# A change to a kernel

A Trainium2 kernel in raw Bass for eight cores. Each change is traced through the code before it is run; then its result is given, and at the end why.

## The inputs

From the reference program:

~~~python
D_MODEL = 1024
BATCH = 1
SEQ = 1024
DEPTH = 1
GRID_W = 64
CTX_LEN = 256
N_MLA_HEADS = 8
MLA_Q_RANK = 256
MLA_KV_RANK = 128
MLA_NOPE_DIM = 64
MLA_ROPE_DIM = 32
MLA_QK_DIM = MLA_NOPE_DIM + MLA_ROPE_DIM
MLA_V_DIM = 64
N_GLA_HEADS = 4
GLA_DK = 64
GLA_DV = 128
GLA_GATE_RANK = 16
GLA_GATE_NORM = 16.0
GLA_CHUNK = 64
D_FF = 2816
MACARON_WEIGHT = 0.5
Q_BLOCK = 128
ROPE_BASE = 10000.0
EPS = 1e-6
N_MOD = 9
D_MLA_OUT = N_MLA_HEADS * MLA_V_DIM
D_GLA_OUT = N_GLA_HEADS * GLA_DV
D_MIX = D_MLA_OUT + D_GLA_OUT
IN_SPLITS = (MLA_Q_RANK, MLA_KV_RANK + MLA_ROPE_DIM, N_GLA_HEADS * GLA_DK, N_GLA_HEADS * GLA_DK,
             D_GLA_OUT, D_GLA_OUT, 2 * GLA_GATE_RANK)
D_IN = 256 + 160 + 256 + 256 + 512 + 512 + 32
kernel_name = "hybrid_mla_gla_macaron_dit_block"
_drawn_inputs = setup_inputs
def setup_inputs(seed: int = 0) -> dict:
    key = jax.random.key(seed)
    ks = jax.random.split(key, 24)
    f32 = jnp.float32
    nrm = lambda k, shape, s: jax.random.normal(k, shape, f32) * s
    L, D = DEPTH, D_MODEL
    return {
        "x": nrm(ks[0], (BATCH, SEQ, D), 1.0),
        "c": nrm(ks[1], (BATCH, D), 1.0),
        "ctx": nrm(ks[2], (BATCH, CTX_LEN, D), 1.0),
        "c_ctx": nrm(ks[3], (D,), 1.0),
        "w_ada": nrm(ks[4], (L, D, N_MOD * D), 0.5 * D ** -0.5),
        "b_ada": nrm(ks[5], (L, N_MOD * D), 0.02),
        "norm_pre": 1.0 + nrm(ks[6], (L, 3, D), 0.05),
        "norm_post": 1.0 + nrm(ks[7], (L, 3, D), 0.05),
        "ffn1_w_in": nrm(ks[8], (L, D, 2 * D_FF), D ** -0.5),
        "ffn1_w_out": nrm(ks[9], (L, D_FF, D), D_FF ** -0.5),
        "ffn2_w_in": nrm(ks[10], (L, D, 2 * D_FF), D ** -0.5),
        "ffn2_w_out": nrm(ks[11], (L, D_FF, D), D_FF ** -0.5),
        "w_in": nrm(ks[12], (L, D, D_IN), D ** -0.5),
        "mla_q_norm": 1.0 + nrm(ks[13], (L, MLA_Q_RANK), 0.05),
        "mla_w_qb": nrm(ks[14], (L, MLA_Q_RANK, N_MLA_HEADS * MLA_QK_DIM), MLA_Q_RANK ** -0.5),
        "mla_kv_norm": 1.0 + nrm(ks[15], (L, MLA_KV_RANK), 0.05),
        "mla_w_kvb": nrm(ks[16], (L, MLA_KV_RANK, N_MLA_HEADS * (MLA_NOPE_DIM + MLA_V_DIM)), MLA_KV_RANK ** -0.5),
        "gla_w_a_fwd": nrm(ks[17], (L, GLA_GATE_RANK, N_GLA_HEADS * GLA_DK), GLA_GATE_RANK ** -0.5),
        "gla_b_a_fwd": nrm(ks[18], (L, N_GLA_HEADS * GLA_DK), 0.1),
        "gla_w_a_bwd": nrm(ks[19], (L, GLA_GATE_RANK, N_GLA_HEADS * GLA_DK), GLA_GATE_RANK ** -0.5),
        "gla_b_a_bwd": nrm(ks[20], (L, N_GLA_HEADS * GLA_DK), 0.1),
        "gla_norm": 1.0 + nrm(ks[21], (L, GLA_DV), 0.05),
        "w_out": nrm(ks[22], (L, D_MIX, D), D_MIX ** -0.5),
    }
def setup_inputs(seed=0):
    import zlib
    import numpy as np
    out = dict(_drawn_inputs(seed))
    spreads = {}
    factors = {'norm_post': 2.913,
     'mla_q_norm': 8.0,
     'mla_kv_norm': 8.0,
     'gla_b_a_fwd': 6.474,
     'gla_b_a_bwd': 6.363,
     'gla_norm': 20.797}
    for name, (base, spread) in spreads.items():
        noise = np.random.default_rng([zlib.crc32(name.encode()), seed]).standard_normal(out[name].shape)
        drawn = base * np.exp(spread * noise) if base else spread * noise
        out[name] = __import__('jax').numpy.asarray(drawn.astype(out[name].dtype))
    for name, factor in factors.items():
        out[name] = (out[name] * factor).astype(out[name].dtype)
    return out
~~~

## The kernel

This version passes the check below. Parts that the changes do not touch are left out, as marked.

~~~python
from contextlib import ExitStack
import numpy as np
import concourse.bass as bass
from concourse import mybir
CORES = 8
P = 128
D = 1024
DK = D // P
LAT = 1024
CTX = 256
TOK = LAT + CTX
FF = 2816
FJ = FF // P
# ... lines 14 to 21 left out
BANK = 512
# ... lines 23 to 31 left out
CHUNKS = [(0, 512, 0), (512, 512, 0), (1024, 256, 1)]
SLOTS = [(1, 2, 3), (4, 5, 6, 7), (8, 9)]
PAIRS = FJ // 2
# ... lines 35 to 37 left out
    pe.matmul(acc, w[0], x[0], start=start, stop=False)
    pe.matmul(acc, w[0], x[1], start=False, stop=False)
    return pe.matmul(acc, w[1], x[0], start=False, stop=stop)
def flat(ap):
    return ap.rearrange("p a b -> p (a b)")
def build(nc, x_t, cond, cond_cols, w_shift, w_ada, b_ada, pre, post, f1_in, f1_out, f2_in, f2_out, w_ks, w_tm, w_ow,
          rope_wa, consts_d, mask_d, gnorm_d, w_qb, w_kvb, w_out, out):
    with ExitStack() as ctx:
        def sem(name):
            return ctx.enter_context(nc.semaphore(name))
# ... lines 48 to 50 left out
        def put(name, shape, dt, at=None):
# ... lines 52 to 73 left out
        rope = put("rope", [P, LAT], F32)
# ... lines 75 to 110 left out
        assert plan["at"] == kb(156)
        w2s = put("w2s", [P, 2, 2, P], F32, at=kb(196))
        u_op = nc.dram_tensor("u_op", [7, PAIRS, P, BANK], F32).ap()
        uc_h, uc_l = (nc.dram_tensor(n, [FJ, P, CTX], F32).ap() for n in ("uc_h", "uc_l"))
        w2_s = nc.dram_tensor("w2_s", [4, PAIRS, P, BANK], F32).ap()
# ... lines 116 to 123 stand in the diff
                          for n, at in (("yw_raw", 2), ("yu_raw", 6)))
        yc_hi, yc_lo = ([put(f"yc_{n}{i}", [P, D], F32R, at=kb(YC_AT[i] + at)) for i in range(YC_RING)]
                        for n, at in (("hi", 0), ("lo", 4)))
        yc_raw = [put(f"yc_raw{i}", [P, D], F32, at=kb(YC_AT[i] + 4)) for i in range(YC_RING)]
        ycu_hi, ycu_lo = ([put(f"ycu_{n}{i}", [P, CTX], F32R, at=kb(YC_AT[i] + at)) for i in range(YC_RING)]
# ... lines 129 to 135 left out
        xin = [put(f"xin{c}", [P, DK, w], F32, at=kb((56, 156, 156)[c])) for c, (_, w, _) in enumerate(CHUNKS)]
        sq_first = put("sq_first", [P, DK, BANK], F32, at=kb(40))
        h_tok = put("h_tok", [P, D], F32, at=kb(0))
        own = put("own", [P, D], F32, at=kb(4))
# ... lines 140 to 152 left out
        assert plan["at"] == kb(72)
        tm_raw = put("tm_raw", [P, DK, 3 * GATES], F32, at=kb(120))
        tm_lo = put("tm_lo", [P, DK, 3 * GATES], F32R, at=kb(120))
        assert plan["at"] == kb(144)
        ks_hi = put("ks_hi", [P, DK, 2 * P], F32R, at=kb(172))
# ... lines 158 to 164 stand in the diff
        kvx = put("kvx", [P, TOK], F32, at=kb(189))
        side = put("side", [P, TOK], F32)
        assert plan["at"] == kb(199)
# ... lines 168 to 246 left out
        cond_in, cond_silu, ada_mul, gains_done = (sem(n) for n in ("cond_in", "cond_silu", "ada_mul", "gains_done"))
        shift_mm, shift_out = sem("shift_mm"), sem("shift_out")
        ADA_A = 2 * DK
        UNITS = [(t, 1) for t in range(2 * DK, 5 * DK)] + [(t, 0) for t in range(2 * DK, 9 * DK)]
# ... lines 251 to 326 left out
        def ada_a_finish(dve):
            dve.wait_ge(ada_mul, ADA_A)
            ada_gains(dve, 1, 2, slice(0, 2), (0,), ())
            dve.wait_ge(gains_done, 1)
        class Norms:
            def __init__(self, n, room, steps, post_s, pre_s):
                self.room, self.steps, self.post_s, self.pre_s = room, steps, post_s, pre_s
                if self.posts():
                    self.added = sem(f"{n}_added")
                self.hi, self.lo, self.squared, self.summed, self.stat, self.rooted, self.scaled = (
                    sem(f"{n}_{x}") for x in ("hi", "lo", "squared", "summed", "stat", "rooted", "scaled"))
# ... lines 338 to 361 stand in the diff
            w = CHUNKS[q.steps[n][1]][1]
            norm_bank_claim(pe, q, n)
            pe.wait_ge(q.summed, (n + 1) * (DK - 1))
            pe.matmul(bank[:, norm_bank(q, n), 0:w], ones[:, :], norm_sq(q, n, 0)[:, 0:w], start=True,
                      stop=True).then_inc(q.stat, 1)
        def norm_sum(pe, q, n, k):
            w = CHUNKS[q.steps[n][1]][1]
            pe.wait_ge(q.squared, n * DK + k + 1)
            if k == 0:
                norm_bank_claim(pe, q, n)
            pe.matmul(bank[:, norm_bank(q, n), 0:w], ones[:, :], norm_sq(q, n, k)[:, 0:w], start=(k == 0),
                      stop=(k == DK - 1)).then_inc(q.stat, 1)
        def norm_square(act, q, n, k):
# ... lines 375 to 377 left out
            else:
                act.wait_ge(q.added, q.posts().index(c) * DK + k + 1)
# ... lines 380 to 397 left out
        def norm_high(act, q, c, k):
            _, w, which = CHUNKS[c]
            if k == 0:
                act.wait_ge(gains_done, q.pre_s + 2)
            act.wait_ge(q.scaled, q.steps.index(("pre", c)) * DK + k + 1)
            act.activation(a_hi[c][:, k], q.room.tmp[:, k % 2, 0:w], ACT.Identity,
                           bias=mods[:, 3 * q.pre_s, k, which:which + 1]).then_inc(q.hi, 1)
        def norm_scale(dve, q, n, k):
            kind, c = q.steps[n]
            _, w, which = CHUNKS[c]
            if k == 0:
                dve.wait_ge(q.rooted, n + 1)
# ... lines 410 to 414 left out
            dve.scalar_tensor_tensor(out=y if kind == "post" else q.room.tmp[:, k % 2, 0:w], in0=y,
                                     scalar=gain[:, k, which:which + 1], in1=q.room.rstd[:, n % 2, 0:w],
                                     op0=ALU.mult, op1=ALU.mult).then_inc(q.scaled, 1)
        def norm_low(dve, q, n, k):
            c = q.steps[n][1]
            _, w, which = CHUNKS[c]
            dve.wait_ge(q.hi, sum(x == "pre" for x, _ in q.steps[:n]) * DK + k + 1)
            dve.scalar_tensor_tensor(out=a_lo[c][:, k], in0=q.room.tmp[:, k % 2, 0:w],
                                     scalar=mods[:, 3 * q.pre_s, k, which:which + 1],
                                     in1=a_hi[c][:, k].bitcast(F32), op0=ALU.add,
                                     op1=ALU.subtract).then_inc(q.lo, 1)
# ... lines 426 to 432 stand in the diff
        NCH, N2_STEPS = len(CHUNKS), len(n2.steps)
        H = FJ
        NS, NE, NU = 9, 8, 7
        STEP_OF = (0, 1, 3, 4, 5, 6, 7)
# ... lines 437 to 440 left out
        B_LOWS = 3 * DK + 4
        x_in = [sem(f"x_in{p}") for p in range(3)]
        x_again = [(x_in[0], 2), (x_in[1], 1), (x_in[2], 2)]
# ... lines 444 to 446 left out
        s_comb, s_hi_s, s_lo_s, p_mm, p1_s, u_s, silu_s, uo_s, uh_s, ul_s, ut_s = (
            sem(n) for n in ("s_comb", "s_hi", "s_lo", "p_mm", "p1", "u_add", "silu", "u_done", "u_high", "u_low",
# ... lines 449 to 452 left out
        def steps_before(n):
            return PLAIN + NS * (n - 1) if n else 0
        def entry(n, e):
            return 4 + NE * (n - 1) + e if n else e
# ... lines 457 to 462 left out
        def x_load(sp, q):
# ... lines 464 to 466 left out
            t0 = 0 if q == 0 else BANK
# ... lines 468 to 671 left out
        def u_store(sp, n, b):
# ... lines 673 to 694 left out
            else:
                for x, src, dst in ((uh_s, uc_room.bitcast(F32), uc_h), (ul_s, v_block(4, v_r).bitcast(F32), uc_l)):
                    sp.wait_ge(x, pair + 1)
# ... lines 698 to 727 stand in the diff
                if n == 1:
                    act.wait_ge(b_lo_s, B_LOWS)
                else:
                    act.wait_ge(u_s, adds_before(n - 1) + 2)
                act.activation(p1_f[:, :], bank[:, 0], ACT.Copy).then_inc(p1_s, 1)
            def silu_plain(tile, h, steps):
                act.wait_ge(p_mm, steps)
                act.activation(v_block(BLOCKS.index((tile, h))), bank[:, PLAIN_BANK[tile + 2 * h]], ACT.Silu)\
                    .then_inc(silu_s, 1)
            def silu(n, b, adds):
                act.wait_ge(u_s, adds_before(n) + adds)
                act.activation(v_block(b), v_block(b), ACT.Silu).then_inc(silu_s, 1)
            def silu_ctx(n):
                act.wait_ge(p_mm, steps_before(n + 1) if n else 4)
# ... lines 742 to 763 left out
            for n in range(1, H):
# ... lines 765 to 788 left out
                if n + 1 < H:
                    s_high(act, n + 1, 2)
# ... lines 791 to 797 stand in the diff
            def plus(out, a, b):
                dve.tensor_tensor(out, a, bank[:, b], ALU.add).then_inc(u_s, 1)
            def place(n, b, own):
                if n % 2:
                    return own[:, :]
                rows_out(dve, b, n // 2)
                return v_block(b)
            def times(n, b, own, adds):
                if n % 2 == 0:
                    return
                dve.wait_ge(u_s, adds_before(n) + adds)
                dve.wait_ge(silu_s, 5 if n == 1 else 5 * (n // 2) + b + 1)
                dve.tensor_tensor(v_block(b), v_block(b), own[:, :], ALU.mult).then_inc(uo_s, 1)
            def times_ctx(n):
                dve.wait_ge(p_mm, steps_before(n + 1))
                dve.wait_ge(silu_s, 5 * (n // 2) + 5)
                dve.tensor_tensor(v_block(4), v_block(4), ctx_bank(), ALU.mult).then_inc(uo_s, 1)
            def c11(n):
                dve.wait_ge(p_mm, steps_before(n) + 2)
# ... lines 817 to 863 left out
            for n in range(1, H):
# ... lines 865 to 901 left out
                if n + 1 < H:
                    s_low(dve, n + 1, 2)
                if not value:
                    u_turn(dve, n, 1)
# ... lines 906 to 960 stand in the diff
        YL = 7 * PAIRS
        NY = YL + FJ
        W2_BEFORE = DK // 2
        w2_in = [*ada_a_in, *shift_in]
        u_in = [sem(f"u_in{i}") for i in range(4)]
        y_full = sem("y_full")
        W_SPLITS, U_SPLITS, P_STEPS, P1_COPIES, U_ADDS = entry(H, 0), B_LOWS, steps_before(H), H - 1, adds_before(H)
# ... lines 968 to 970 left out
        def y_read(eng, s):
            if s < YL:
                q, p = divmod(s, PAIRS)
                if p == PAIRS - 1:
                    eng.wait_ge(y_full, 4 * (q + 1))
                else:
                    eng.wait_ge(p_mm, P_STEPS + s + 1 - q)
            else:
                eng.wait_ge(p_mm, P_STEPS + s + 1 - 7)
# ... lines 980 to 1001 stand in the diff
            if s >= YL:
                t = s - YL
                sp.dma_start(yc_raw[t % YC_RING][:, :], f1_out[t]).then_inc(w2_in[s % 4], 16)
                for dst, src in ((ycu_hi, uc_h), (ycu_lo, uc_l)):
                    sp.dma_start(dst[t % YC_RING][:, :].bitcast(F32), src[t]).then_inc(u_in[s % 4], 16)
                return
            q, p = divmod(s, PAIRS)
            i = Y_ORDER[q]
            if i in W2_PART:
                a, h = W2_PART[i]
                src = f1_out[2 * p + a, :, h * BANK:(h + 1) * BANK]
            else:
                if p == 0:
                    sp.wait_ge(w2s_out, 16 * len(PIECES))
                src = w2_s[W2_SUM[i], p]
            sp.dma_start(yw_raw[s % Y_RING][:, :], src).then_inc(w2_in[s % 4], 16)
            sp.dma_start(yu_raw[s % Y_RING][:, :], u_op[i, p]).then_inc(u_in[s % 4], 16)
        def y_high(act, s):
# ... lines 1020 to 1026 left out
            act.wait_ge(u_in[s % 4], 16 * u_loads(s))
            act.activation(yu_hi[t][:, :], yu_raw[t][:, :], ACT.Copy).then_inc(b_hi_s, 1)
        def y_low(dve, s):
            dve.wait_ge(s_hi_s, W_SPLITS + s + 1)
            if s >= YL:
                t = (s - YL) % YC_RING
                dve.tensor_tensor(yc_lo[t][:, :], yc_raw[t][:, :], yc_hi[t][:, :].bitcast(F32), ALU.subtract)\
                    .then_inc(s_lo_s, 1)
                return
            t = s % Y_RING
            dve.tensor_tensor(yw_lo[t][:, :], yw_raw[t][:, :], yw_hi[t][:, :].bitcast(F32), ALU.subtract)\
                .then_inc(s_lo_s, 1)
            dve.wait_ge(b_hi_s, U_SPLITS + s + 1)
            dve.tensor_tensor(yu_lo[t][:, :], yu_raw[t][:, :], yu_hi[t][:, :].bitcast(F32), ALU.subtract)\
                .then_inc(b_lo_s, 1)
# ... lines 1042 to 1058 left out
        def y_latent(pe, s):
            q, p = divmod(s, PAIRS)
            t = s % Y_RING
            pe.wait_ge(s_lo_s, W_SPLITS + s + 1)
# ... lines 1063 to 1071 left out
            if p < PAIRS - 1:
                last.then_inc(p_mm, 1)
        def y_context(pe, s):
            j = s - YL
            t = j % YC_RING
            pe.wait_ge(s_lo_s, W_SPLITS + s + 1)
            pe.wait_ge(u_in[s % 4], 16 * u_loads(s))
            for m in range(DK):
                b = 4 + m // 2
# ... lines 1081 to 1088 stand in the diff
                              j == FJ - 1 and m % 2 == 1)
                if j == FJ - 1 and m % 2:
                    last.then_inc(b_full(("yc", b)), 1)
            if j < FJ - 1:
                last.then_inc(p_mm, 1)
        def y_product(pe, s):
            (y_latent if s < YL else y_context)(pe, s)
# ... lines 1096 to 1099 left out
        def y_add(dve, q, part=range(4)):
            def plus(out, a, b):
                dve.tensor_tensor(out, a, bank[:, b], ALU.add).then_inc(u_s, 1)
            for m in part:
                dve.wait_ge(y_full, 4 * q + m + 1)
                low, high = res[1][:, m], res[1][:, 4 + m]
                if q == 1:
                    dve.wait_ge(p1_s, P1_COPIES + m + 1)
                    plus(res[0][:, m], low, 4 + m)
                elif q == 2:
                    dve.wait_ge(u_s, U_ADDS + m + 1)
                    plus(low, low, m)
                elif q == 3:
                    dve.wait_ge(u_s, U_ADDS + 4 + m + 1)
                    plus(high, low, 4 + m)
                elif q == 4:
                    dve.wait_ge(u_s, U_ADDS + 8 + m + 1)
                    plus(res[0][:, 4 + m], high, m)
                elif q == 5:
                    dve.wait_ge(u_s, U_ADDS + 12 + m + 1)
                    plus(low, low, 4 + m)
                    plus(high, high, 4 + m)
                else:
                    dve.wait_ge(u_s, U_ADDS + 16 + 2 * m + 1)
                    plus(low, low, m)
        def y_ready(eng, c, k):
            if c == 2:
                freed(eng, ("yc", 4 + k // 2))
            else:
                eng.wait_ge(u_s, U_ADDS + ((k + 1 if k < 4 else 9 + k) if c == 0 else (25 + k if k < 4 else 10 + 2 * k)))
        CTX_TILE = LAT // P
        def chunk_of(t):
# ... lines 1132 to 1145 stand in the diff
            at(66, ("pa", (5, range(2))))
            at(69, ("pa", (5, range(2, 4))))
# ... lines 1148 to 1219 stand in the diff
        STEPS = (
            [("gT", 0), ("zo", 0), ("tm", 0), ("kT", 0), ("ld", 0), ("ld", 1), ("tm", 1), ("lv", 0), ("ld", 2), ("G", 0),
             ("tm", 2), ("lv", 1), ("ld", 3), ("tm", 3), ("lv", 2), ("ld", 4)] +
            [("z", 1), ("z", 2), ("lv", 3), ("ld", 5), ("z", 3), ("R", 0), ("tm", 4)] + many("E", 1, 2, 3) +
# ... lines 1224 to 1227 left out
            many("V", 0, 1) + [("s", 0)] + many("V", 2, 3) + [("max", 0), ("exp", 0), ("S", 2)] + many("V", 4, 5) +
            [("s", 1)] + many("V", 6, 7) + [("max", 1), ("exp", 1)] + many("V", 8, 9) + [("K", 1), ("t", 0), ("o", 0)] +
            [x for h in range(2, HEADS) for x in [("s", h), ("max", h)] +
             ([("K", h // 2 + 1), ("exp", h), ("pv", h - 2), ("t", h - 1)] if h % 2 and h < HEADS - 1 else
# ... lines 1232 to 1238 stand in the diff
            had[b] += 1
        six = 0
        for kind, i in MIX + STEPS:
# ... lines 1242 to 1267 left out
        for kind, i in STEPS:
# ... lines 1269 to 1280 left out
        def full(eng, name):
            b, n = turns[name]
            eng.wait_ge(bank_full[b], n + 1)
            return bank[:, b]
# ... lines 1285 to 1291 left out
        def kq_bank(name, c):
            t0 = CTX if name == "side" and c == 2 else 0
# ... lines 1294 to 1315 left out
        wq_in, wkv_in, mask_in, rope_in, gnorm_in = (sem(f"{n}_in") for n in ("wq", "wkv", "mask", "rope", "gnorm"))
        ow_hi_s, ks_lo_s, ow_lo_s, ow_mm, tm_hi_s, tm_lo_s, ga_out, own_ones, own_out, qa_scaled, gate_out = (
# ... lines 1318 to 1334 left out
        KS_LOADS, LOADS = 4, 20
# ... lines 1336 to 1377 left out
        def raw_load(sp, l):
            if l == 0:
# ... lines 1380 to 1386 stand in the diff
        def second_sync(sp):
# ... lines 1388 to 1418 stand in the diff
            sp.dma_start(wq_raw[:, :, :], w_qb).then_inc(wq_in, 16)
            full(sp, ("gk", 7))
# ... lines 1421 to 1452 left out
        def second_tensor(pe):
# ... lines 1454 to 1460 left out
            def kq(c, m, k):
                name, w = ("kv", "side")[m], CHUNKS[c][1]
                if k == 0 and not (m and c == 2):
                    claim(pe, (name, c))
                acc = kq_bank(name, c)
                if c == 0 and m == 0 and k == 0:
                    pe.wait_ge(ks_lo_s, KS_LOADS)
                if c == 2:
                    pe.wait_ge(n2.lo, 2 * DK + k + 1)
                elif k == 0:
                    pe.wait_ge(n2.lo, DK * (c + 1))
                x = slice(m * P, (m + 1) * P)
                last = split3(pe, acc, (ks_hi[:, k, x], ks_lo[:, k, x]), (a_hi[c][:, k], a_lo[c][:, k]),
                              k == 0 and (c < 2 or m == 0), k == DK - 1 and (c < 2 or m == 1))
                if k == DK - 1:
                    last.then_inc(b_full((name, c)), 1)
            def own_col(r):
# ... lines 1478 to 1574 left out
            def kvs(c):
                t0, w, _ = CHUNKS[c]
# ... lines 1577 to 1656 left out
            def mT(_):
                acc = flat(wide_claim(pe, ("mT", 0)))
                for name in (("pv", HEADS - 1), ("pv", HEADS - 2), ("o", 0)):
                    freed(pe, name)
# ... lines 1661 to 1670 stand in the diff
            for kind, i in MIX + STEPS:
                do.get(kind, skip)(i)
            assert wide % 2 == 0
# ... lines 1674 to 1730 left out
        def second_scalar(act):
            def copy(dst, src):
                return act.activation(dst, src, ACT.Copy)
            def root(name, width):
# ... lines 1735 to 1746 left out
            def kv(c):
                t0, w, _ = CHUNKS[c]
                full(act, ("side" if c == 2 else "kv", c))
                copy(kvx[:, t0:t0 + w], kq_bank("kv", c)).then_inc(b_free(("kv", c)), 1)
            def side_(c):
                t0, w, _ = CHUNKS[c]
                full(act, ("side", c))
                copy(side[0:2 * GRANK, t0:t0 + w], kq_bank("side", c)[0:2 * GRANK]).then_inc(ga_out, 1)
            def oa(_):
# ... lines 1756 to 1760 left out
            def og(_):
# ... lines 1762 to 1764 left out
            def ts(k):
# ... lines 1766 to 1768 left out
                landed, loads = tm_in[k % TM_IN]
# ... lines 1770 to 1789 left out
            def ld(l):
# ... lines 1791 to 1813 left out
            def kvs(c):
                t0, w, _ = CHUNKS[c]
# ... lines 1816 to 1881 left out
            def row(i):
                if i == 0:
                    freed(act, ("o", 0))
                for half in range(2):
                    src = full(act, ("row", i, half))
                    dst = rows[:, i] if i < 3 else row_last[:, :]
# ... lines 1888 to 1913 left out
            do = {"gT": gT, "kT": kT, "zo": zo_, "tm": tm,
                  "ld": ld, "g1": lambda i: g1_high(0, HALVES[i:i + 1]), "qd": qd, "z": z, "E": E, "T": T, "kvs": kvs, "wq": wq, "wkv": wkv, "qT": qT, "kvn": kvn,
                  "q": q, "rot": rot, "V": V, "K": K, "exp": exp, "t": t_, "o": o, "row": row, "mT": mT, "wo": wo}
            def own_high(r):
                hi, _, src = split_of(KS_LOADS + r)
                act.wait_ge(raw_in[(KS_LOADS + r) % RAW], 16 * ((KS_LOADS + r) // RAW + 1))
                if r >= OW_SLOTS:
                    own_read(act, r - OW_SLOTS)
                copy(hi, src).then_inc(ow_hi_s, 1)
# ... lines 1923 to 1930 stand in the diff
            act.preload_act_table_set(EXP_LN)
            for kind, i in MIX:
                mix_do.get(kind, skip)(i)
# ... lines 1934 to 1983 left out
        def minus_on(dve):
            def minus(dst, src, hi):
                return dve.tensor_tensor(dst, src, hi.bitcast(F32), ALU.subtract)
            def own_low(r):
# ... lines 1988 to 1991 left out
        def second_vector(dve, minus, own_low):
            def side_(c):
                t0, w, _ = CHUNKS[c]
# ... lines 1995 to 1998 left out
                dst = side[r, t0:t0 + w]
                if c == 2:
                    dve.tensor_copy(dst, src[r, 0:w]).then_inc(b_free(("side", c)), 1)
# ... lines 2002 to 2005 left out
                dve.tensor_tensor(dst, dst, src[r, 0:w], ALU.add).then_inc(b_free(("side", c)), 1)
            def oa(_):
                freed(dve, ("oa", 0))
                dve.tensor_scalar(q_a, q_a, stat("qa"), None, ALU.mult).then_inc(qa_scaled, 1)
            def ts(k):
# ... lines 2011 to 2025 left out
            def ld(l):
# ... lines 2027 to 2196 left out
                dve.scalar_tensor_tensor(out=mix[:, x], in0=src[:, VD:2 * VD], scalar=stat("sum", h), in1=mix[:, x],
                                         op0=ALU.mult, op1=ALU.add).then_inc(b_free(("pv", h)), 1)
# ... lines 2199 to 2212 left out
            def evacuate(b):
# ... lines 2214 to 2216 left out
            def scaled_(x):
                n, k = x
                if n2.steps[n][0] == "post":
# ... lines 2220 to 2222 left out
                    if k == DK - 1:
                        norm_add(dve, n2, n, k)
                else:
                    if k >= 2:
# ... lines 2227 to 2234 stand in the diff
            for kind, i in MIX:
                mix_do.get(kind, skip)(i)
            for kind, i in STEPS:
                do.get(kind, skip)(i)
# ... lines 2239 to 2288 left out
            dve.scalar_tensor_tensor(out=h_tok[:, :], in0=tmp[:, :], scalar=stat("y2"), in1=h_tok[:, :], op0=ALU.mult,
                                     op1=ALU.add).then_inc(own_sum, 1)
        def second_pool(pool):
            pool.wait_ge(p_mm, steps_before(H))
            for l in range(KS_LOADS):
                hi, lo, src = split_of(l)
# ... lines 2295 to 2303 stand in the diff
            full(pool, ("side", 2))
            pool.memset(keep[:, :], 1.0).then_inc(filled, 1)
# ... lines 2306 to 2309 left out
            pool.wait_ge(n2.scaled, N2_STEPS * DK)
# ... lines 2311 to 2398 left out
        def _(dve):
# ... lines 2400 to 2412 left out
            minus, own_low = minus_on(dve)
# ... lines 2414 to 2434 left out
    at = np.cumsum([0, QRANK, KVRANK, ROPE, GATES, GATES, GH * GDV, GH * GDV, 2 * GRANK])
# ... lines 2436 to 2458 left out
        order = (np.arange(LAT) + core * P) % LAT
        own = {"x_t": np.concatenate([x[0][order], ctx[0]]).T.reshape(DK, P, TOK).transpose(1, 0, 2)}
# ... lines 2461 to 2492 left out
~~~

## The check

Each version is built for the chip and then run in the instruction-level simulator with its race detector on. The run must end, and the outputs must be finite and agree with the reference within bounds. A version can fail by a data race, a semaphore race, a deadlock, NaN or inf, wrong values, a read of memory that it has not written, or a refusal by the build. The simulator fills memory that was never written with NaN and refuses most reads of bytes that still belong to an earlier tile. The race detector takes semaphore waits and drains, with what follows from them, as order. Queue order serves between TensorE's matmuls and transposes, except in the row-tile case below; on another engine it does not order a compute instruction's write after an earlier compute instruction's read, whatever the distance. It also counts as data races, when nothing orders them, two engines on one PSUM bank and 32-partition quadrant, reads included; two matmuls from different row tiles of one tiling mode into one bank and quadrant; and two Pool instructions in which different Q7 cores both read or both write the same 16 partitions, the cores being counted from each operand's start partition. A wait on an engine's compute instruction covers its earlier compute instructions. Most reads of SBUF or PSUM bytes last written under another tensor's name are refused, padding included.

## Change 1, to the kernel above

~~~diff
--- before.py
+++ after.py
@@ -116,8 +116,8 @@
         res = [put(f"res{c}", [P, DK, w], F32, at=kb((0, 16, 32)[c])) for c, (_, w, _) in enumerate(CHUNKS)]
         a_hi = [put(f"a_hi{c}", [P, DK, w], F32R, at=kb((40, 72, 104)[c])) for c, (_, w, _) in enumerate(CHUNKS)]
         a_lo = [put(f"a_lo{c}", [P, DK, w], F32R, at=kb((56, 88, 112)[c])) for c, (_, w, _) in enumerate(CHUNKS)]
-        Y_RING, YC_RING = 5, 4
-        Y_AT, YC_AT = (104, 112, 120, 128, 136), (124, 134, 104, 114)
+        Y_RING, YC_RING = 9, 6
+        Y_AT, YC_AT = (72, 80, 88, 104, 96, 112, 120, 128, 136), (112, 72, 122, 132, 82, 92)
         yw_hi, yw_lo, yu_hi, yu_lo = ([put(f"{n}{i}", [P, BANK], F32R, at=kb(Y_AT[i] + at)) for i in range(Y_RING)]
                                       for n, at in (("yw_hi", 0), ("yw_lo", 2), ("yu_hi", 4), ("yu_lo", 6)))
         yw_raw, yu_raw = ([put(f"{n}{i}", [P, BANK], F32, at=kb(Y_AT[i] + at)) for i in range(Y_RING)]
@@ -158,7 +158,7 @@
         ks_lo = put("ks_lo", [P, DK, 2 * P], F32R)
         RAW, OW_SLOTS = 4, 4
         ks_raw = put("ks_raw", [P, 4, BANK], F32, at=kb(189))
-        OW_AT = ((16, 18), (20, 22), (24, 26), (28, 30))
+        OW_AT = ((10, 12), (191, 196), (164, 166), (168, 170))
         ow_hi = [put(f"ow_hi{i}", [P, BANK], F32R, at=kb(OW_AT[i][0])) for i in range(OW_SLOTS)]
         ow_lo = [put(f"ow_lo{i}", [P, BANK], F32R, at=kb(OW_AT[i][1])) for i in range(OW_SLOTS)]
         raw = [put(f"raw{i}", [P, BANK], F32, at=kb(OW_AT[i][1])) for i in range(OW_SLOTS)]
@@ -338,24 +338,24 @@
             def posts(self):
                 return [c for kind, c in self.steps if kind == "post"]
         def norm_bank(q, n):
-            return (0, 4, 0, 1, 0, 1)[n]
-        SUMMED = 4
+            return n % 2
+        SUMMED = 3
         def norm_sq(q, n, k):
             if n < SUMMED and k == 0:
                 return q.room.rstd[:, n % 2]
             return sq_first[:, k] if n == 0 else q.room.sq[:, k % 2]
         def norm_stats(n):
             return n if n < SUMMED else SUMMED + (n - SUMMED) * DK
-        def norm_accumulate(pool, q, n, k):
+        def norm_accumulate(dve, q, n, k):
             w = CHUNKS[q.steps[n][1]][1]
-            pool.wait_ge(q.squared, n * DK + k + 1)
+            dve.wait_ge(q.squared, n * DK + k + 1)
             if k >= 2:
-                pool.wait_ge(q.summed, n * (DK - 1) + k - 1)
+                dve.wait_ge(q.summed, n * (DK - 1) + k - 1)
             acc = norm_sq(q, n, 0)[:, 0:w]
-            pool.tensor_tensor(acc, acc, norm_sq(q, n, k)[:, 0:w], ALU.add).then_inc(q.summed, 1)
+            dve.tensor_tensor(acc, acc, norm_sq(q, n, k)[:, 0:w], ALU.add).then_inc(q.summed, 1)
         def norm_bank_claim(pe, q, n):
             if n < 4:
-                pe.wait_ge(u_s, U_ADDS + (13, 18, 25, 26)[n])
+                pe.wait_ge(u_s, U_ADDS + (13, 26, 25, 26)[n])
             if n >= 2:
                 pe.wait_ge(q.rooted, n - 1)
         def norm_total(pe, q, n):
@@ -426,7 +426,7 @@
         def norm_add(eng, q, n, k):
             c = q.steps[n][1]
             again, loads = x_again[c]
-            eng.wait_ge(again, 16 * (loads + 1))
+            eng.wait_ge(again, 16 * (loads + DK))
             eng.wait_ge(q.scaled, n * DK + k + 1)
             eng.tensor_tensor(res[c][:, k], res[c][:, k], xin[c][:, k], ALU.add).then_inc(q.added, 1)
         n2 = Norms("n2", room1, [(kind, c) for c in (0, 1, 2) for kind in ("post", "pre")], 0, 1)
@@ -698,30 +698,28 @@
                     sp.dma_start(dst[2 * pair:2 * pair + 2].rearrange("a p t -> p a t"), src).then_inc(u_out[4], 16)
         PIECES = [(p, x) for p in range(PAIRS) for x in range(BANK // P)]
         w2s_in, w2s_done, w2s_out = (sem(f"w2s_{n}") for n in ("in", "done", "out"))
-        def w2s_load(sp, i):
-            if i >= len(PIECES):
-                return
+        def w2s_load(pool, i):
             p, x = PIECES[i]
             if i:
-                sp.wait_ge(w2s_out, 16 * i)
+                pool.wait_ge(w2s_out, 16 * i)
             for a in range(2):
-                sp.dma_start(w2s[:, a], f1_out[2 * p + a].rearrange("p (h m) -> p h m", h=2)[:, :, x * P:(x + 1) * P])\
+                pool.dma_start(w2s[:, a], f1_out[2 * p + a].rearrange("p (h m) -> p h m", h=2)[:, :, x * P:(x + 1) * P])\
                     .then_inc(w2s_in, 16)
-        def w2s_store(sp, i):
-            if i >= len(PIECES):
-                return
+        def w2s_store(pool, i):
             p, x = PIECES[i]
-            sp.wait_ge(w2s_done, i + 1)
-            sp.dma_start(w2_s[:, p, :, x * P:(x + 1) * P].rearrange("k p m -> p k m"),
-                         w2s[:, :, :, :].rearrange("p a h m -> p (a h) m")).then_inc(w2s_out, 16)
+            pool.wait_ge(w2s_done, i + 1)
+            pool.dma_start(w2_s[:, p, :, x * P:(x + 1) * P].rearrange("k p m -> p k m"),
+                           w2s[:, :, :, :].rearrange("p a h m -> p (a h) m")).then_inc(w2s_out, 16)
         def first_pool(pool):
             a11, a21, a12, a22 = (w2s[:, a, h] for a in range(2) for h in range(2))
             for i in range(len(PIECES)):
+                w2s_load(pool, i)
                 pool.wait_ge(w2s_in, 32 * (i + 1))
                 link(pool, "pool", pool.tensor_tensor(a22, a21, a22, ALU.add))
                 link(pool, "pool", pool.tensor_tensor(a21, a11, a21, ALU.subtract))
                 link(pool, "pool", pool.tensor_tensor(a11, a22, a11, ALU.subtract))
                 pool.tensor_tensor(a12, a12, a11, ALU.subtract).then_inc(w2s_done, 1)
+                w2s_store(pool, i)
         def first_scalar(act):
             def p1(n):
                 act.wait_ge(p_mm, steps_before(n) + 1)
@@ -791,7 +789,7 @@
                 if value:
                     silu(n, 2, 6)
                     silu(n, 3, 7)
-            for s in range(2):
+            for s in range(Y_LEAD):
                 y_high(act, s)
             u_high(act, H - 1)
         def first_vector(dve):
@@ -906,55 +904,54 @@
                     u_turn(dve, n, 2)
                 if n == H - 1:
                     y_low(dve, 0)
+                    y_low(dve, 1)
                 c21(n)
                 if not value:
                     u_turn(dve, n, 3)
-            y_low(dve, 1)
+            y_low(dve, 2)
             times_ctx(H - 1)
+            y_low(dve, 3)
             u_low(dve, H - 1)
         def first_sync(sp):
             w1_load(sp, 2)
-            for i in range(2):
-                w2s_load(sp, i)
-                w2s_store(sp, i)
             ada_load(sp, 0)
             for n in range(1, H):
                 gate = n % 2 == 1
-                piece = 2 * n
                 def unit_load(i):
                     if (n, i) in UNIT_AT and UNIT_AT[n, i] + 1 < len(UNITS):
                         ada_load(sp, UNIT_AT[n, i] + 1)
-                w2s_load(sp, piece)
+                if n == H - 1:
+                    y_load(sp, 0)
                 if not gate:
                     u_store(sp, n - 1, 3)
                 unit_load(0)
                 if not gate:
                     u_store(sp, n - 1, 4)
                 unit_load(1)
-                w2s_store(sp, piece)
                 if n + 2 < H:
                     w1_load(sp, n + 2)
                 if gate:
                     u_store(sp, n, 0)
+                if n == H - 1:
+                    y_load(sp, 1)
+                    y_load(sp, 2)
                 unit_load(2)
-                w2s_load(sp, piece + 1)
                 if n == H - 1:
-                    y_load(sp, 0)
+                    y_load(sp, 3)
                 if gate:
                     u_store(sp, n, 1)
                 if n == H - 1:
-                    y_load(sp, 1)
+                    y_load(sp, 4)
                 unit_load(3)
                 if gate:
                     u_store(sp, n, 2)
-                w2s_store(sp, piece + 1)
-            y_load(sp, 2)
+            y_load(sp, 5)
             u_store(sp, H - 1, 3)
-            y_load(sp, 3)
+            y_load(sp, 6)
+            y_load(sp, 7)
             u_store(sp, H - 1, 4)
-            sp.wait_ge(ada_mul, ADA_A + len(UNITS))
-            sp.dma_start(rope[:, :], rope_wa).then_inc(rope_in, 16)
-            y_load(sp, 4)
+            y_load(sp, 8)
+        Y_LEAD, YC_LEAD = 4, 3
         Y_ORDER = (0, 1, 4, 5, 6, 3, 2)
         W2_PART = {0: (0, 0), 1: (1, 0), 6: (1, 1)}
         W2_SUM = {2: 2, 3: 3, 4: 0, 5: 1}
@@ -980,22 +977,27 @@
         def y_load(sp, s):
             if s == 0:
                 rows_out(sp, 0, H // 2 - 1)
-            if s < 2:
-                sp.wait_ge(p_mm, steps_before(H - 1) + STEP_OF[4 + s] + 1)
-            elif s == 2:
+                sp.wait_ge(s_lo_s, entry(H - 1, 0))
+            elif s == 1:
+                sp.wait_ge(s_lo_s, entry(H, 0))
+            elif s == 3:
+                sp.wait_ge(p_mm, steps_before(H - 1) + STEP_OF[4] + 1)
+            elif s == 5:
+                sp.wait_ge(p_mm, steps_before(H - 1) + STEP_OF[5] + 1)
+            elif s == 6:
                 sp.wait_ge(p_mm, steps_before(H))
-            elif s == 3:
+            elif s == 7:
                 sp.wait_ge(u_s, adds_before(H))
                 rows_out(sp, 1, H // 2)
-            elif s == 4:
+            elif s == 8:
                 for b in range(5):
                     rows_out(sp, b, H // 2)
-            elif s < YL:
-                y_read(sp, s - 5)
-            elif s < YL + YC_RING:
-                y_read(sp, (YL - 4, YL - 3, YL - 1, YL - 1)[s - YL])
-            else:
+            elif s >= YL + YC_RING:
                 y_read(sp, s - YC_RING)
+            elif s >= YL:
+                y_read(sp, (69, 73, 73, 73, 74, 76)[s - YL])
+            elif s >= Y_RING:
+                y_read(sp, s - Y_RING)
             if s >= 4:
                 sp.wait_ge(s_lo_s, W_SPLITS + s - 3)
                 sp.wait_ge(b_lo_s, U_SPLITS + min(s - 3, YL))
@@ -1081,8 +1083,6 @@
                 if j == 0 and m % 2 == 0:
                     claim(pe, ("yc", b))
                     pe.wait_ge(u_s, U_ADDS + 16 + m + 2)
-                    if m == 0:
-                        pe.wait_ge(n2.rooted, 2)
                 x = slice(m * P, (m + 1) * P)
                 last = split3(pe, bank[:, b, m % 2 * CTX:(m % 2 + 1) * CTX], (yc_hi[t][:, x], yc_lo[t][:, x]),
                               (ycu_hi[t][:, :], ycu_lo[t][:, :]), j == 0 and m % 2 == 0,
@@ -1132,14 +1132,18 @@
             return 0 if t < 4 else 1 if t < 8 else 2
         def many(kind, *n):
             return [(kind, i) for i in n]
+        TM_IN = 5
         def mixed():
             after = {s: [] for s in range(NY)}
             def at(s, *items):
                 after[s].extend(items)
             C = YL
-            at(8, ("ksl", 0), ("x", 0))
-            at(20, ("x", 1))
-            at(C + 18, ("x", 2))
+            for k in range(DK):
+                at(4 + 2 * k, ("x", (0, k)))
+                at(20 + 2 * k, ("x", (1, k)))
+            for l in range(4):
+                at(37 + 2 * l, ("ksl", l))
+            at(45, ("rope", 0))
             for q in range(7):
                 if q != 5:
                     at(PAIRS * (q + 1), ("pa", (q, range(4))))
@@ -1148,72 +1152,77 @@
             for k in range(DK):
                 at(46 + k if k < 4 else 56 + (k - 4) // 2, ("sq", (0, k)))
                 at(61 + 3 * k // 2, ("sc", (0, k)))
-                at(62 + 3 * (k + 1) // 2 - (k == DK - 1), ("sq", (1, k)))
+                at((62, 64, 65, 67, 68, 70, 71, 72)[k], ("sq", (1, k)))
+                at(C + 1 + k // 3, ("sq", (2, k)))
+                at(C + 14 + k, ("sc", (2, k)))
+                if k < 6:
+                    at(C + 16 + k, ("sq", (3, k)))
+                if k < 5:
+                    at(C + 17 + k, ("ps", (3, k)))
             for k in range(DK + 2):
-                at(76 + k, ("sc", (1, k)))
-            for k in range(DK):
-                at(C + 1 + k // 2, ("sq", (2, k)))
-                at(C + 9 + k, ("sc", (2, k)))
-                at(C + 11 + k if k < DK - 1 else C + 17, ("sq", (3, k)))
-            for n, x in enumerate((60, 75, C + 7, C + 20)):
-                at(x, ("sum", n), ("root", n))
-            at(C + 11, *many("h", 0, 1))
-            at(C + 13, *many("hc", 0, 1))
-            at(C + 21, ("sc", (3, 0)))
+                at(C + 4 + k, ("sc", (1, k)))
+            for n, x, y in ((0, 58, 60), (1, 74, C + 2), (2, C + 4, C + 6)):
+                at(x, ("acc", n))
+                at(y, ("sum", n), ("root", n))
+            at(C + 7, *many("h", 0, 1))
+            at(C + 14, *many("hc", 0, 1))
+            at(C + 16, *many("owl", 0, 1))
+            at(C + 20, *many("ow", 0, 1))
             order = []
             for s in range(NY):
-                if s + 2 < NY:
-                    order.append(("w", s + 2))
+                for x in range(NY):
+                    if x >= Y_LEAD and s == x - (Y_LEAD if x < YL else YC_LEAD):
+                        order.append(("w", x))
                 order.append(("y", s))
                 order += after[s]
+                for x in range(Y_RING, NY):
+                    if s == (x - Y_RING if x < YL else (71, 73, 73, 73, 74, 76)[x - YL] if x < YL + YC_RING else
+                             x - YC_RING):
+                        order.append(("ld", x))
             parts = [("kq", (c, m, k)) for c in (0, 1) for m in range(2) for k in range(DK)]
             def some(n):
                 nonlocal order, parts
                 order, parts = order + parts[:n], parts[n:]
-            order += [("ev", b) for b in range(4, 8)]
-            order += many("tml", *range(4))
-            for k in range(DK):
-                order += [("sc", (3, 1 + k)), ("sq", (4, k))]
+            order += [("x", (2, k)) for k in range(DK)] + many("owl", 2, 3) + many("tml", *range(TM_IN))
+            order += [("sq", (3, 6)), ("ps", (3, 5)), ("sq", (3, 7)), ("ps", (3, 6)), ("ev", 4), ("ev", 5),
+                      ("ps", (3, 7)), ("root", 3), ("ev", 6), ("ev", 7), ("own", 0), ("own", 1), *many("owl", 4, 5)]
+            for k in range(DK + 2):
+                order.append(("sc", (3, k)))
+                if k < DK:
+                    order.append(("sq", (4, k)))
+                if 1 <= k <= DK:
+                    order.append(("ps", (4, k - 1)))
                 some(1)
-            order += [("sc", (3, DK + 1)), ("root", 4), *many("owl", *range(4))]
-            some(2)
+            order.append(("root", 4))
             for k in range(DK):
                 order.append(("sc", (4, k)))
                 if k:
                     order.append(("sq", (5, k - 1)))
-                if k == DK - 2:
-                    order.append(("owh", 0))
+                if k >= 2:
+                    order.append(("ps", (5, k - 2)))
                 some(1)
-            order += [("owd", 0), ("owh", 1), ("sq", (5, DK - 1)), ("root", 5), ("owd", 1), ("ow", 2), ("ow", 3),
-                      ("kvc", 0), ("sidec", 0)]
-            some(2)
-            for r in range(4):
+            order += [("ow", 2), ("sq", (5, DK - 1)), ("ps", (5, DK - 2)), ("ow", 3), ("ps", (5, DK - 1)), ("root", 5),
+                      ("ow", 4), ("ow", 5), ("kvc", 0), ("sidec", 0)]
+            for r in range(2, 6):
                 order += [("own", r), ("owl", r + 4)]
-            for k in range(DK + 2):
-                if k >= 2:
-                    order.append(("owh", 2 + k))
-                order.append(("sc", (5, k)))
-                if k >= 3:
-                    order.append(("owd", 1 + k))
-                if k >= 2:
+            for k in range(DK + 6):
+                if 2 <= k < DK + 4:
+                    order.append(("owh", 4 + k))
+                if k < DK + 2:
+                    order.append(("sc", (5, k)))
+                if 3 <= k < DK + 5:
+                    order.append(("owd", 3 + k))
+                if 2 <= k < DK + 2:
                     order += [("kq", (2, m, k - 2)) for m in range(2)]
                 if k >= 4:
-                    order.append(("own", k))
-                    order.append(("owl", k + 4))
-                some(4 if k < 2 else 1)
-            some(len(parts))
-            order += [("kvc", 2), ("sidec", 1), ("sidec", 2), ("kvc", 1)]
-            for r in range(10, 2 * DK):
-                if r + 2 < 2 * DK:
-                    order.append(("owh", r + 2))
-                if r + 1 < 2 * DK:
-                    order.append(("owd", r + 1))
-                order.append(("own", r))
-                if r + 4 < 2 * DK:
-                    order.append(("owl", r + 4))
-            order += [("oac", 0), ("ogc", 0), *many("ts", *range(DK))]
+                    order.append(("own", 2 + k))
+                    if 6 + k < 2 * DK:
+                        order.append(("owl", 6 + k))
+                some(2)
+            assert not parts
+            order += [("kvc", 2), ("sidec", 2), ("oac", 0), ("ogc", 0), *many("ts", *range(TM_IN)), ("kvc", 1),
+                      ("sidec", 1), *many("ts", *range(TM_IN, DK))]
             return order
-        TM_IN = 5
         RAW, OW_SLOTS = 4, 4
         MIX = mixed()
         ROWS_AT = {2: (0,), 4: (1,), 6: (2,), 7: (3,)}
@@ -1232,7 +1241,7 @@
               [("exp", h), *many("row", *ROWS_AT.get(h, ())), ("t", h - 1), ("pv", h - 2)])] +
             [("t", HEADS - 1), ("pv", HEADS - 2), ("wo", 0), ("wo", 1), ("pv", HEADS - 1), ("g1", 0), ("mT", 0),
              ("wo", 2), ("wo", 3), ("g1", 1)])
-        SIDE_ORDER = (1, 2, 3)
+        SIDE_ORDER = (1, 3, 2)
         turns, had = {}, [0] * 8
         def turn(name, b):
             turns[name] = b, had[b]
@@ -1380,7 +1389,11 @@
                 sp.wait_ge(p_mm, steps_before(H))
                 sp.wait_ge(w2s_out, 16 * len(PIECES))
             if l == KS_LOADS:
-                sp.wait_ge(n2.scaled, 4 * DK)
+                sp.wait_ge(n2.scaled, 2 * DK)
+                full(sp, ("h", 1))
+                sp.wait_ge(ks_lo_s, KS_LOADS)
+            if l == KS_LOADS + 2:
+                sp.wait_ge(n2.added, 2 * DK)
             if l >= KS_LOADS + RAW:
                 own_read(sp, l - KS_LOADS - RAW)
             sp.dma_start(split_of(l)[2], w_ks[l] if l < KS_LOADS else w_ow[l - KS_LOADS]).then_inc(raw_in[l % RAW], 16)
@@ -1388,31 +1401,33 @@
             def tm_load(k):
                 sp.dma_start(tm_raw[:, k], w_tm[k]).then_inc(tm_in[k % TM_IN][0], 16)
             def xin_load(c):
-                if c == 0:
+                c, k = c
+                if c == 0 and k == 0:
                     sp.wait_ge(p_mm, steps_before(H))
-                if c == 2:
+                if c == 2 and k == 0:
                     sp.wait_ge(n2.added, 2 * DK)
                 t0, w, _ = CHUNKS[c]
-                sp.dma_start(xin[c][:, :, :], x_t[:, :, t0:t0 + w]).then_inc(x_again[c][0], 16)
+                sp.dma_start(xin[c][:, k], x_t[:, k, t0:t0 + w]).then_inc(x_again[c][0], 16)
             for kind, i in MIX:
-                if kind == "w" and i + 3 < NY:
-                    y_load(sp, i + 3)
+                if kind == "ld":
+                    y_load(sp, i)
+                if kind == "rope":
+                    sp.wait_ge(ada_mul, ADA_A + len(UNITS))
+                    sp.dma_start(rope[:, :], rope_wa).then_inc(rope_in, 16)
                 if kind == "x":
                     xin_load(i)
                 if kind == "ksl":
-                    for l in range(KS_LOADS):
-                        raw_load(sp, l)
+                    raw_load(sp, i)
                 if kind == "owl":
                     raw_load(sp, KS_LOADS + i)
                 if kind == "tml":
                     if i == 0:
                         full(sp, ("yc", 7))
                     tm_load(i)
-            full(sp, ("og", 0))
-            tm_load(4)
             for k in range(TM_IN, DK):
                 sp.wait_ge(tm_hi_s, k - TM_IN + 1)
                 tm_load(k)
+            full(sp, ("side", 1))
             full(sp, ("side", 2))
             sp.dma_start(gnorm_row[:, :], gnorm_d.partition_broadcast(P)).then_inc(gnorm_in, 16)
             sp.dma_start(mask_raw[:, :, :], mask_d).then_inc(mask_in, 16)
@@ -1661,10 +1676,7 @@
                 turned(acc, mix).then_inc(w_full(("mT", 0)), 1)
             def skip(_):
                 pass
-            def sq_(x):
-                if x[0] >= SUMMED:
-                    norm_sum(pe, n2, *x)
-            do = {"h": h, "kq": lambda x: kq(*x), "own": own_col, "y": lambda s: y_product(pe, s), "sq": sq_,
+            do = {"h": h, "kq": lambda x: kq(*x), "own": own_col, "y": lambda s: y_product(pe, s), "ps": lambda x: norm_sum(pe, n2, *x),
                   "sum": lambda n: norm_total(pe, n2, n), "gT": gT, "kT": kT, "zo": zo_,
                   "tm": tm, "lv": lv, "z": z, "E": E, "T": T, "S": S, "o": o, "kvs": kvs, "qT": qT, "q": q, "V": V,
                   "K": K, "s": s, "t": t_, "pv": pv, "row": row, "mT": mT}
@@ -1923,8 +1935,8 @@
             def scaled_(x):
                 n, k = x
                 kind, c = n2.steps[n]
-                if kind == "pre" and k < DK:
-                    norm_high(act, n2, c, k)
+                if kind == "pre" and 1 <= k <= DK:
+                    norm_high(act, n2, c, k - 1)
             mix_do = {"w": lambda s: y_high(act, s), "sq": lambda x: norm_square(act, n2, *x),
                       "pa": lambda x: y_copy(act) if x[0] == 0 else None, "root": lambda n: norm_root(act, n2, n), "sc": scaled_, "hc": h, "ow": own_high, "owh": own_high, "kvc": kv,
                       "sidec": side_, "oac": oa, "ogc": og, "ts": ts}
@@ -2227,8 +2239,12 @@
                         norm_low(dve, n2, n, k - 2)
                     if k < DK:
                         norm_scale(dve, n2, n, k)
-            mix_do = {"w": lambda s: y_low(dve, s), "ev": evacuate, "sc": scaled_,
-                      "pa": lambda x: y_add(dve, *x) if x[0] else None, "ow": own_low, "owd": own_low, "sidec": side_, "oac": oa, "ts": ts}
+            def sq_(x):
+                n, k = x
+                if n < SUMMED and k >= 2:
+                    norm_accumulate(dve, n2, n, k - 1)
+            mix_do = {"w": lambda s: y_low(dve, s), "ev": evacuate, "sc": scaled_, "sq": sq_,
+                      "acc": lambda n: norm_accumulate(dve, n2, n, DK - 1), "pa": lambda x: y_add(dve, *x) if x[0] else None, "ow": own_low, "owd": own_low, "sidec": side_, "oac": oa, "ts": ts}
             do = {"zo": zo_, "ld": ld, "g1": lambda i: g1_low(0, (i,)), "lv": lv, "G": G, "qd": qd, "z": z, "R": R,
                   "E": E, "S": S, "o": o, "kvn": kvn, "wq": wq, "wkv": wkv, "qT": qT, "q": q, "V": V, "K": K,
                   "max": maximum, "t": t_, "pv": pv, "mT": mT, "wo": wo}
@@ -2295,9 +2311,6 @@
                 pool.wait_ge(raw_in[l % RAW], 16 * (l // RAW + 1))
                 link(pool, "pool", pool.tensor_copy(hi, src))
                 pool.tensor_tensor(lo, src, hi.bitcast(F32), ALU.subtract).then_inc(ks_lo_s, 1)
-            for n in range(SUMMED):
-                for k in range(1, DK):
-                    norm_accumulate(pool, n2, n, k)
             full(pool, ("og", 0))
             pool.memset(side[2 * GRANK:2 * GRANK + 1, :], 1.0).then_inc(own_ones, 1)
             pool.wait_ge(own_ones, 1)
~~~

### Trace

1. The diff in order.
- Y_RING 5→9, YC_RING 4→6, new addresses within 72-144 KiB.
- OW_AT slots move to 10/12, 191/196, 164/166, 168/170.
- norm_bank becomes `n % 2`, SUMMED 4→3, `norm_accumulate` moves to DVE, claim for n=1 is 26.
- `norm_add` waits for `loads + DK`.
- w2s DMAs move from SP to Pool.
- y_high/y_low lead becomes 4 (3 for context). first_sync is reordered and y_load's waits are rewritten.
- The yc wait on `n2.rooted` goes.
- MIX is rewritten, and SIDE_ORDER is (1, 3, 2).
- raw_load's waits change, xin loads go per k, and the rope load moves to step 45.
- `full(og)` on SP goes.
- `norm_high` is delayed by one item.
- DVE gains `sq` and `acc` items.

2. Do the latent ring and the context ring overlap unsafely? Latent steps 68..76 sit at 112, 120, 128, 136, 72, 80, 88, 104, 96. Each yc slot is 10 KiB.
- yc0, 112-122, meets steps 68 and 69: y_read 69.
- yc1, 72-82, meets 72 and 73: 73.
- yc2, 122-132, meets 69 and 70: 73.
- yc3, 132-142, meets 70 and 71: 73.
- yc4, 82-92, meets 73 and 74: 74.
- yc5, 92-102, meets 74 and 76: 76, which is `y_full` 28.

The tuple (69, 73, 73, 73, 74, 76) covers every overlap.

3. Can the loads deadlock at the seam? DVE runs y_low(0) and y_low(1) before c21(21), so it needs y_load(0) and y_load(1). Those wait for s_lo entry(21,0)=164 and entry(22,0)=172, both counted before y_low(0). y_load(3) waits for a PE step. The act engine then runs y_high(0..3), and DVE y_low(2), times_ctx, y_low(3). y_load(7) needs s_lo W+4, which is y_low(3). y_load(8) needs W+5, which is y_low(4) at MIX step 0, fed by y_load(4). No cycle shows. What phase one kept in 72-104 is left out, so those first waits cannot be matched to their bytes.

4. Per-slot semaphores: `w2_in[s % 4]` is raised again only after `s_lo_s >= W_SPLITS + s - 3`, that is after y_low(s-4). y_load(82), placed after step 76, needs y_low(78), placed at step 75. In the last trip, load 98 comes after step 92 and its split at 95. One load per semaphore is in flight.

5. w2s on Pool: load i waits `w2s_out` 16*i, both halves give 32*(i+1), and the store waits `w2s_done` i+1. For piece 0, 1 and 43 the chain is serial. The DMAs are plain, which the Pool queue may issue. The Trainium skill, in "DMA: Bandwidth & Descriptors", says that only the full increment means the data landed; every wait here is a full one.

6. Norm banks. Norm 0, bank 0: q=4's first add is count 13. Norm 1, bank 1: q=6 adds are 25..28, so m=1 is 26. Norms 2 and 3 add rooted 1 and 2. Context products use banks 4-7, so norm 1 has left bank 4 and the removed `n2.rooted` wait guards nothing there. Bank 4 itself is covered by `U_ADDS + 16 + m + 2`.

7. DVE accumulation: sq(1,k) falls at 62, 64, 65, 67, 68, 70, 71, 72 and sc(0,k) at 61, 62, 64, 65, 67, 68, 70, 71. At 65 DVE accumulates k=1, whose square needs added 2, given by sc(0,2) at 64. At 72 it accumulates k=6, whose square needs added 7, from sc(0,7) at 71. No circle.

8. Could sq(2,1) at C+1 overwrite sq[1] while DVE accumulates (1,7)? Root 1 now comes later, at C+2, so it no longer protects. But sq(2,0) reads chunk 1 behind y_ready, which is `u_s >= U_ADDS + 25`. DVE issues that add at step C, after acc(1) at step 74, and a wait covers DVE's earlier instructions. Ordered. sq(3,0) then follows root 2, which requires the total and hence all 21 sums.

9. tmp ring: the act item sc k runs high(k-1), and DVE item k runs low(k-2) then scale(k). low(k-2) needs the high issued at act item k-1. For k=9 the low is 7 and the high came at item 8. Ten items serve eight blocks.

10. a_hi[1] 72-88 and a_lo[1] 88-104 now lie on yc1, yc4 and yc5. Is the PE finished with them when they are written? high(3,0) needs scaled, which needs root 3, which needs PE's ps(3,7), which PE issues after its last y. Matmuls complete in order, as the Trainium skill says in "TensorE: Matmul & The Clock Gate". Hence covered.

11. OW slots. Slot 0, 10-14, is res[0] blocks 5 and 6: SP waits `n2.scaled` 16 and `full(h,1)`, the last readers. Slots 2 and 3, 164-172, are xin[1]'s upper half: SP waits `n2.added` 16, while xin[2] ends at 164. Slot 1, 191-193 and 196-198, lies on ks_raw (`ks_lo_s` 4), kvx columns 512..1023 and side columns 512..1023. kvc 0 writes 189-191, kvc 2 193-194, sidec 0 194-196, sidec 2 198-199, all clear. kvc 1 and sidec 1 come after ogc, whose bank fills with own 15.

12. Evacuation order is now sidec 0, 2, 1, so `ga_out` counts are 1 for c=0, 2 for c=2, 3 for c=1. SIDE_ORDER (1, 3, 2) has exactly these values by c. Its use is in left-out lines, but it was (1, 2, 3) for the order 0, 1, 2.

13. MIX counts: kq parts 10 + 8 leave 14 of 32, gone after seven double trips. The owh items run 6..15, owd 6..15, own 0..1, 2..5, 6..15, owl 0..15. owh 10 at k=6 needs own 6, issued at k=4. Part 16, kq(1,0,0), waits n2.lo 16, reached in the sc(3) items.

14. xin per k: eight DMAs of 16 reach 16*(loads+8), and norm_add waits for all. tm_load(4) no longer waits for og; its bytes 132-135 are context slot bytes, freed by `full(yc,7)`. The semaphore behind tm_in[4] is left out. Later SP loads still follow og, since `tm_hi_s` needs ts, which comes after ogc.

15. No fault follows from the printed lines. The riskiest new access is the act engine's write of sq[1] at sq(2,1), closed by the `u_s` wait at U_ADDS + 25; next is OW slot 1 inside kvx and side, closed by kvc 1 and sidec 1 coming last. What stays open is the phase-one contents of 72-104, the tm_in definition and ada buffers. The forecast is a pass.

Verdict before the run: it passes the check (chance of passing: 73 in 100).

### Result

The version failed with a semaphore race.

~~~text
SemaphoreRace: SP (I-1231) increments semaphore 157:u_in1 from 336 to 352 and is not ordered after PE (I-8668)'s wait for it >= 336, which can be met by SP (I-1207) (incremented it to 320), SP (I-1208) (incremented it to 336) and also by SP (I-1208) (incremented it to 336) and this update: on hardware the wait may pass after either.
~~~

## Trying a fix

Semaphore u_in1 takes one load from each of latent steps 1, 5, ..., 73: 19*16 = 304. Context step 77 adds two, I-1207 to 320 and I-1208 to 336, and PE's wait in `y_context` wants 336. I-1231 is the first u load of step 81, to 352. That load waits for `y_low(77)`, which for a context step waits for no u load, and for `y_read(74)`; neither follows PE's wait at step 77. With YC_RING = 4 the ring wait was `y_read(77)`. YC_RING = 6 broke this for step 81 and every later context load, since the semaphores still turn over every four steps. A repair must order load s after PE's step s-4. Waiting there needs no further semaphores and leaves the `u_loads` counts alone.

~~~diff
--- before.py
+++ after.py
@@ -993,8 +993,8 @@
                 for b in range(5):
                     rows_out(sp, b, H // 2)
-            elif s >= YL + YC_RING:
-                y_read(sp, s - YC_RING)
+            elif s >= YL + 4:
+                y_read(sp, s - 4)
             elif s >= YL:
-                y_read(sp, (69, 73, 73, 73, 74, 76)[s - YL])
+                y_read(sp, (69, 73, 73, 73)[s - YL])
             elif s >= Y_RING:
                 y_read(sp, s - Y_RING)
~~~

Load s now follows PE's product s-4, so also its u_in wait; loads 81 and 82 wait for 77 and 78, past the old 74 and 76, and slot reuse stays covered. Splits of s stand at step s-3 and product s-4 needs none of them; SP has nothing else to issue between these loads, so no cycle appears. No count changes. The weight is on faults that this one hid: the tm_in semaphores, phase-one bytes, or later second-phase order. Chance of passing: 66 in 100.

The patched version passed the check.

The run confirms that waiting for PE's step s-4 closes the race and does not deadlock in the simulator; the patched version was not run on a chip. The patch cures the fault. "A repair must order load s after PE's step s-4" is too strong: a semaphore per ring slot would also do. It gives up the two-step lead of the six-slot ring, for the `yc_raw` loads too, although `s_lo_s` already guards their semaphore `w2_in`.

## Why change 1 failed

The rule is that a wait for at least a count of DMA increments, like this one, races with a further increment that is ordered neither after the wait nor after the increments it counted. Before the change `y_read(sp, s - YC_RING)` with `YC_RING` 4 gave that order: the wait that freed the ring slot also freed the semaphore. For steps 77 to 80, whose semaphores were last used by latent steps, `b_lo_s` still gives it.

A chip could be harmed (not run): the Trainium skill, in "DMA: Bandwidth & Descriptors", states that two in-flight DMAs sharing a semaphore can satisfy the earlier wait before its data lands, so PE could read incomplete `ycu_hi` or `ycu_lo`.

The trace in hindsight. Step 4 went wrong. It opened with "`w2_in[s % 4]` is raised again only after `s_lo_s >= W_SPLITS + s - 3`" and closed with "One load per semaphore is in flight". That holds for `w2_in`, whose wait precedes the split, and does not carry over to `u_in`, which was never counted. The printed `y_low` returns for `s >= YL` before touching `b_hi_s` or `b_lo_s`, `min(s - 3, YL)` stops the `b_lo_s` guard at the last latent step, and the context wait on `u_in` stands in `y_context` on PE. Setting ring depth 6 beside `s % 4` would have shown the gap.

Step 2 is right about bytes but tests only them. Step 15's "No fault follows" rests on step 4. The recounted figures in steps 2, 3, 6 and 13 stand.

To carry over. When a buffer ring grows deeper than the set of DMA semaphores it indexes, check for each semaphore separately that the next load is ordered after the wait on it, or after the increments which that wait counts; a guard through another engine's split does not cover operands that skip that split.
